# A change to a kernel

A Trainium2 kernel in Tile for eight cores. Each change is traced through the code before it is run; then its result is given, and at the end why.

## The inputs

From the reference program:

~~~python
D_MODEL = 1024
BATCH = 1
SEQ = 512
DEPTH = 1
N_META = 16
BLOCK = 128
N_PAD = BLOCK - N_META
EPS = 1e-6
N_BRANCH = 4
SB_DIM = 64
SB_HEADS = D_MODEL // 128
SB_W = SB_HEADS * SB_DIM
RET_QK = 64
RET_V = 128
RET_HEADS = D_MODEL // 256
RET_QK_W = RET_HEADS * RET_QK
RET_V_W = RET_HEADS * RET_V
RW_DIM = 64
RW_HEADS = D_MODEL // 128
RW_W = RW_HEADS * RW_DIM
RW_W_LORA = 64
RW_A_LORA = 64
RW_V_LORA = 32
RW_G_LORA = 128
RW_IN = 3 * RW_W + RW_W_LORA + RW_A_LORA + RW_G_LORA
RW_LN_EPS = 64e-5
SW_DIM = 64
SW_QH = D_MODEL // 128
SW_KVH = SW_QH // 4
SW_G = SW_QH // SW_KVH
SW_Q_W = SW_QH * SW_DIM
SW_KV_W = SW_KVH * SW_DIM
WINDOW = 128
D_FF = 4 * D_MODEL
IN_SIZES = (SB_W, SB_W, SB_W,
            RET_QK_W, RET_QK_W, RET_V_W, RET_V_W,
            RW_IN,
            SW_Q_W, SW_KV_W, SW_KV_W,
            N_BRANCH * D_MODEL)
N_IN = 3 * SB_W + 2 * RET_QK_W + 2 * RET_V_W + RW_IN + SW_Q_W + 2 * SW_KV_W + N_BRANCH * D_MODEL
~~~

The reference program's inputs, by name, type and shape, before any split over the cores:

~~~text
x: bfloat16 [1, 512, 1024]
meta: bfloat16 [16, 1024]
norm1_g: bfloat16 [1, 1024]
w_in: bfloat16 [1, 1024, 9728]
rw_mu: bfloat16 [1, 1792]
rw_w0: bfloat16 [1, 512]
rw_w2: bfloat16 [1, 64, 512]
rw_a0: bfloat16 [1, 512]
rw_a2: bfloat16 [1, 64, 512]
rw_g2: bfloat16 [1, 128, 512]
rw_kk: bfloat16 [1, 512]
rw_ka: bfloat16 [1, 512]
rw_rk: bfloat16 [1, 8, 64]
rw_ln_g: bfloat16 [1, 512]
rw_ln_b: bfloat16 [1, 512]
rw_v0: bfloat16 [0, 512]
rw_v1: bfloat16 [0, 1024, 32]
rw_v2: bfloat16 [0, 32, 512]
sw_qn_g: bfloat16 [1, 64]
sw_kn_g: bfloat16 [1, 64]
sw_sink: bfloat16 [1, 8]
p_sb: bfloat16 [1, 512, 1024]
p_ret: bfloat16 [1, 512, 1024]
p_rw: bfloat16 [1, 512, 1024]
p_sw: bfloat16 [1, 512, 1024]
w_o: bfloat16 [1, 1024, 1024]
norm2_g: bfloat16 [1, 1024]
w_up: bfloat16 [1, 1024, 4096]
w_down: bfloat16 [1, 4096, 1024]
~~~

## The kernel

This version passes the check below. Parts that the changes do not touch are left out, as marked.

~~~python
from contextlib import contextmanager
import numpy as np
import ml_dtypes
import concourse.bass as bass
import concourse.tile as tile
from concourse import mybir
BF = mybir.dt.bfloat16
F32 = mybir.dt.float32
F16 = mybir.dt.float16
U16 = mybir.dt.uint16
I32 = mybir.dt.int32
A = mybir.AluOpType
AF = mybir.ActivationFunctionType
AX = mybir.AxisListType
ALL8 = ("core_a", "core_b", "hbm")
GROUPS = [list(range(8))]
C0 = -0.5 * float(np.exp(-0.5))
NEG = -1.0e30
def input_shard_spec():
    last = (None, None, ALL8)
    vec = (None, ALL8)
    return {
        "rw_w0": vec, "rw_a0": vec, "rw_kk": vec, "rw_ka": vec, "rw_ln_g": vec, "rw_ln_b": vec,
        "rw_w2": last, "rw_a2": last, "rw_g2": last, "rw_rk": (None, ALL8, None),
        "sw_sink": vec,
        "p_sb": last, "p_ret": last, "p_rw": last, "p_sw": last,
        "w_up": last, "w_down": (None, None, ("core_b", "hbm")),
    }
# ... lines 29 to 67 left out
def build(tc, ins, outs, dbg=None):
# ... lines 69 to 81 left out
    with tc.sbuf_pool(name="sb", bufs=1) as P, tc.psum_pool(name="ps", bufs=1) as PP:
        def sb(shape, dt, name, tag=None, bufs=1):
            return P.tile(shape, dt, name=name, tag=tag or name, bufs=bufs)
        cnt = [0]
        def pair(tag="B"):
            return bank(tag=tag + "0"), bank(tag=tag + "1")
        def bank(dt=F32, tag="bank"):
            cnt[0] += 1
            return PP.tile([128, 512] if dt == F32 else [128, 1024], dt, name=f"pk{cnt[0]}", tag=tag, bufs=2 if tag == "bank" else 1)
        turn = [0]
        def any_bank(dt=F32):
            turn[0] += 1
            return bank(dt, ("bank", "mix", "B0", "B1", "bank", "rwk", "A0", "A1")[turn[0] % 8])
        pinned = [False]
        last = [None]
        def behind(ins, prev):
            tc.add_manual_dep(ins.ins, prev.ins.name, mybir.DependencyInfo(mybir.DependencyClass.NoSync, mybir.DependencyReason.DATA), reason="order")
        def pin(ins):
            if pinned[0]:
                if last[0] is not None:
                    behind(ins, last[0])
                last[0] = ins
            return ins
        def mm(out, lhsT, rhs, start=True, stop=True):
            return pin(nc.tensor.matmul(out, lhsT, rhs, start=start, stop=stop))
        def tp(out, in_, idn):
            return pin(nc.tensor.transpose(out, in_, idn))
        @contextmanager
        def later(n=3000):
            was = pinned[0]
            pinned[0] = False
            with tc.high_priority(offset=-n):
                yield
            pinned[0] = was
        dma = nc.sync.dma_start
        onesb = sb([128, 1], BF, "onesb")
        nc.vector.memset(onesb[:], 1.0)
        warm = sb([128, 1], BF, "warm")
        nc.scalar.activation(warm[:], onesb[:], AF.Tanh)
        wz = sb([128, 512], BF, "wz")
        nc.vector.memset(wz[:], 0.0)
        pwz = bank(tag="mix")
        for i in range(18):
            nc.tensor.matmul(pwz[:], wz[:, 0:128], wz[:], start=True, stop=True)
        X = sb([128, 4, 1024], BF, "X")
        FR = sb([128, 4, 1024], BF, "FR")
        XM = sb([128, 1024], BF, "XM")
        nc.vector.memset(XM[:], 0.0)
        xr = ins["x"][0].rearrange("(b p) d -> p b d", p=128)
        dma(X[:, 0], xr[:, 0])
        dma(XM[112:128, :], ins["meta"][:, :])
        G1B = sb([128, 8], BF, "G1B")
        nc.scalar.dma_start(G1B[:], ins["norm1_g"][0].rearrange("(k p) -> p k", p=128))
        dma(X[:, 1], xr[:, 1])
        CB = sb([128, 640], BF, "CB")
        ident = CB[:, 0:128]
        mask4 = CB[:, 128:640]
        nc.scalar.dma_start(ident, d_cb[:, 0:128])
        dma(X[:, 2], xr[:, 2])
        dma(X[:, 3], xr[:, 3])
        wi = ins["w_in"][0].rearrange("(k p) n -> p k n", p=128)
        WZ = sb([128, 8, 640], BF, "WZ")
        WT = sb([128, 8, 512], BF, "WT")
        WG = sb([128, 8, 4, 128], BF, "WG")
        WV2 = sb([128, 8, 64], BF, "WV2")
        def wseg(dst, off):
            dma(dst, wi[:, :, bass.ds(off, dst.shape[-1])])
        PV = sb([128, 16], BF, "PV")
        PL = sb([128, 16], BF, "PL")
        PF = sb([128, 16], F32, "PF")
        nc.vector.memset(PV[:], 0.0)
        nc.vector.memset(PL[:], 0.0)
        mu = ins["rw_mu"][0]
        def pcol(q, t, c, lo, hi, src):
            q(t[lo:hi, c:c + 1], src.unsqueeze(1))
        sd = nc.scalar.dma_start
        gp = nc.gpsimd.dma_start
        W2X = sb([65, 64], BF, "W2X")
        A2X = sb([128, 64], BF, "A2X")
        pcol(gp, PV, 1, 0, 128, mu[1536:1664])
        pcol(gp, PV, 4, 0, 64, ins["rw_a0"][0])
        pcol(gp, PV, 5, 0, 64, ins["rw_kk"][0])
        pcol(gp, PV, 6, 0, 64, ins["rw_ka"][0])
        sd(W2X[0:64, :], ins["rw_w2"][0])
        sd(W2X[64:65, :], ins["rw_w0"][:, :])
        sd(A2X[64:128, :], ins["rw_a2"][0])
        dma(WZ[:, :, 128:384], wi[:, :, 4608:4864])
        pcol(dma, PV, 0, 0, 64, mu[bass.ds(pid * 64, 64)])
        pcol(dma, PV, 0, 64, 128, mu[bass.ds(pid * 64 + 512, 64)])
        wseg(WZ[:, :, 0:64], pid * 64 + 3072)
        wseg(WZ[:, :, 64:128], pid * 64 + 3584)
        TM = sb([128, 2, 129], F32, "TM")
        dma(TM[:], d_tm[:, :].rearrange("p (a t) -> p a t", a=2))
        CSX = sb([65, 2, 129], BF, "CSX")
        dma(CSX[64:65], d_cs[:, :].rearrange("p (a t) -> p a t", a=2))
        dma(mask4, d_cb[:, 128:640])
        wseg(WT[:, :, 448:512], pid * 64 + 4096)
        BR = sb([128, 4, 64], BF, "BR")
        dma(BR[:, 0], mu[bass.ds(pid * 64 + 1024, 64)].partition_broadcast(128))
        CM = sb([128, 7, 2, 64], U16, "CM")
        dma(CM[:], d_cm[:, :].rearrange("p (l a t) -> p l a t", l=7, a=2))
        wseg(WZ[:, :, 512:576], pid * 64)
        wseg(WZ[:, :, 576:640], pid * 64 + 512)
        wseg(WZ[:, :, 384:448], (pid // 2) * 64 + 1536)
        wseg(WZ[:, :, 448:512], (pid // 2) * 64 + 1792)
        DEC = sb([128, 528], F32, "DEC")
        for q in range(2):
            dma(DEC[64 * q:64 * q + 64, :], d_dec[bass.ds(pid, 1), q, :][0].partition_broadcast(64))
        wseg(WT[:, :, 0:64], pid * 64 + 1024)
        wseg(WT[:, :, 64:128], (pid // 4) * 64 + 5504)
        wseg(WT[:, :, 128:192], pid * 64 + 2048)
        wseg(WT[:, :, 192:256], (pid // 4) * 64 + 5376)
        wseg(WT[:, :, 256:320], pid * 64 + 4864)
        wseg(WT[:, :, 320:384], pid * 64 + 2560)
        RM = sb([128, 8], F32, "RM")
        dma(RM[:], d_rm[bass.ds(pid, 1), :][0].partition_broadcast(128))
        SWB = sb([128, 288], F32, "SWB")
        IDF = sb([128, 128], F16, "IDF")
        dma(IDF[:], d_id[:, :])
        dma(SWB[:], d_bias[bass.ds(pid, 1), :, :][0])
        for b in range(4):
            wseg(WG[:, :, b], pid * 128 + 5632 + 1024 * b)
        PW = sb([128, 2, 8, 128], BF, "PW")
        for p0, j0, n in ((0, 0, "p_sb"), (64, 0, "p_ret"), (64, 1, "p_rw"), (0, 1, "p_sw")):
            dma(PW[p0:p0 + 64, j0], ins[n][0].rearrange("(r p) n -> p r n", p=64))
        XO = sb([64, 1024], BF, "XO")
        dma(XO[:], ins["x"][0, bass.ds(pid * 64, 64), :])
        WU = sb([128, 8, 512], BF, "WU")
        dma(WU[:], ins["w_up"][0].rearrange("(k p) n -> p k n", p=128))
        WD = sb([128, 32, 256], BF, "WD")
        PM = sb([128, 8], F32, "PM")
        mh = sb([128, 16], F32, "mh")
        nc.gpsimd.memset(mh[:], -0.5)
        hT = sb([128, 8, 641], BF, "hT")
        nc.gpsimd.memset(hT[:, :, 0:113], 0.0)
        th = sb([65, 640], BF, "th")
        nc.gpsimd.memset(th[:], 0.0)
        nc.gpsimd.memset(th[64:65, :], 1.0)
        ssx = sb([128, 5], F32, "ssx")
        junk = FR[:, 3]
        rsx = sb([128, 5], F32, "rsx")
        pinned[0] = True
        hc = {}
        pza = zt_ps = None
        hi_ = {}
        def h_stat(c):
            src = XM[:] if c == 0 else X[:, c - 1]
            nc.scalar.activation(junk, src, AF.Square, accum_out=ssx[:, c:c + 1])
            v = nc.gpsimd.tensor_scalar(out=ssx[:, c:c + 1], in0=ssx[:, c:c + 1], scalar1=1.0 / 1024, scalar2=1e-6, op0=A.mult, op1=A.add)
            if c:
                behind(v, pw_[0])
            pw_[0] = nc.gpsimd.tensor_tensor(out=rsx[:, c:c + 1], in0=ssx[:, c:c + 1], in1=mh[:, 0:1], op=A.pow)
            return pw_[0]
        pw_ = [None]
        dve = [None]
        def in_turn(ins):
            if dve[0] is not None:
                behind(ins, dve[0])
            dve[0] = ins
            return ins
        DG = {}
        def h_diag(c):
            D = DG[c] = sb([128, 128], BF, f"diag{c}", f"swt{c}" if c < 4 else "rkp")
            hi_[c] = in_turn(nc.vector.tensor_scalar(out=D[:], in0=ident, scalar1=rsx[:, c:c + 1], scalar2=None, op0=A.mult))
        def h_block(c):
            H = XM[:] if c == 0 else X[:, c - 1]
            D = DG[c]
            n, lo = (16, 112) if c == 0 else (128, 0)
            for q in range(1 if c == 0 else 2):
                ks = range(8) if c == 0 else range(4 * q, 4 * q + 4)
                pt = bank(tag=("bank", "bank")[q] if c % 2 else ("mix", "rwk")[q])
                for i, k in enumerate(ks):
                    mm(pt[:, i * n:i * n + n], H[:, k * 128:(k + 1) * 128], D[:, lo:128])
                t0 = 1 + 128 * c + lo
                if EV[c][q]:
                    for i, k in enumerate(ks):
                        nc.scalar.activation(hT[:, k, t0:t0 + n], pt[:, i * n:i * n + n], AF.Identity, scale=G1[:, k:k + 1])
                else:
                    pv = pt[:, 0:n * len(ks)].rearrange("p (k t) -> p k t", t=n)
                    in_turn(nc.vector.tensor_tensor(out=hT[:, ks[0]:ks[-1] + 1, t0:t0 + n], in0=pv, in1=G1[:, ks[0]:ks[-1] + 1].unsqueeze(2).to_broadcast([128, len(ks), n]), op=A.mult))
        EV = ((0,), (0, 0), (0, 1), (0, 1), (0, 1))
        SEQ = "d0 d1 h0 d2 h1 d3 h2 w0 d4 h3 w1 h4 w2 r0 r1 w3 r2 w4 r3 r4".split()
        G1 = sb([128, 8], F32, "G1")
        nc.gpsimd.tensor_copy(G1[:], G1B[:])
        def z_block(ps, col, c):
            main, meta = ps
            o = meta[:, 0:16] if c == 0 else main[:, 128 * c - 128:128 * c]
            lo, hi = (113, 129) if c == 0 else (128 * c + 1, 128 * c + 129)
            for k in range(8):
                mm(o, WZ[:, k, col:col + 128], hT[:, k, lo:hi], start=(k == 0), stop=(k == 7))
        pwa = pair("A")
        prk = pair("B")
        h_stat(0)
        for step in SEQ:
            c = int(step[1])
            if step[0] == "d":
                if c < 4:
                    lastpow = h_stat(c + 1)
                h_diag(c)
            elif step[0] == "h":
                h_block(c)
            elif step[0] == "w":
                z_block(pwa, 128, c)
            else:
                z_block(prk, 0, c)
        lasth = hi_[4]
        with tc.issue_after(lastpow.ins):
            pcol(gp, PL, 0, 0, 128, mu[1664:1792])
            pcol(gp, PL, 1, 0, 64, ins["rw_rk"][0, 0])
            gp(BR[:, 1], ins["rw_ln_g"][0].partition_broadcast(128))
            gp(BR[:, 2], ins["rw_ln_b"][0].partition_broadcast(128))
            pcol(gp, PL, 2, 0, 64, ins["sw_qn_g"][0])
            pcol(gp, PL, 3, 0, 64, ins["sw_kn_g"][0])
            gp(BR[:, 3, 0:1], ins["sw_sink"][0].partition_broadcast(128))
            G2 = sb([128, 64], BF, "G2")
            gp(G2[:], ins["rw_g2"][0])
            N2 = sb([128, 8], BF, "N2")
            gp(N2[:], ins["norm2_g"][0].rearrange("(k p) -> p k", p=128))
            onesf = sb([128, 528], F32, "onesf")
            nc.gpsimd.memset(onesf[:], 1.0)
            KR = sb([64, 5, 2, 128], BF, "KR")
            BK = sb([64, 5, 2, 128], BF, "BK")
            sqk = sb([64, 640], BF, "sqk")
            rkp = sb([64, 640], BF, "rkp")
            for tt in (KR, BK):
                nc.gpsimd.memset(tt[:, 0, :, 0:112], 0.0)
            nc.gpsimd.memset(sqk[:, 0:112], 0.0)
            nc.gpsimd.memset(rkp[:, 0:112], 0.0)
            T = sb([128, 5, 128], BF, "T")
            TT = sb([128, 5, 128], BF, "TT")
            XS = sb([128, 5, 128], BF, "XS")
            nc.gpsimd.memset(XS[:], 0.0)
            for tt in (T, TT):
                nc.gpsimd.tensor_copy(tt[:], ident.unsqueeze(1).to_broadcast([128, 5, 128]))
        def shift_mix(ps, m, m1, out):
            main, meta = ps
            t = sb([128, 528], F32, f"smt{cnt[0]}", "smt", 2)
            nc.scalar.activation(t[:, 0:16], meta[:, 0:16], AF.Identity, scale=m1)
            nc.scalar.activation(t[:, 16:528], main[:], AF.Identity, scale=m1)
            nc.vector.tensor_copy(out[:, 0:1], t[:, 0:1])
            nc.vector.scalar_tensor_tensor(out=out[:, 1:17], in0=meta[:, 0:16], scalar=m, in1=t[:, 1:17], op0=A.mult, op1=A.add)
            nc.vector.scalar_tensor_tensor(out=out[:, 17:528], in0=main[:, 0:511], scalar=m, in1=t[:, 17:528], op0=A.mult, op1=A.add)
        with tc.issue_after(lasth.ins):
            nc.vector.tensor_copy(PF[:], PV[:])
            nc.vector.tensor_scalar(out=PM[:, 0:3], in0=PF[:, 0:3], scalar1=-1.0, scalar2=1.0, op0=A.mult, op1=A.add)
            nc.vector.tensor_scalar(out=PM[:, 3:5], in0=PF[:, 3:5], scalar1=0.5, scalar2=None, op0=A.mult)
            nc.vector.tensor_scalar(out=PM[:, 5:6], in0=PF[:, 6:7], scalar1=0.5, scalar2=None, op0=A.mult)
            nc.vector.tensor_scalar(out=PM[:, 6:7], in0=PF[:, 6:7], scalar1=-0.5, scalar2=1.0, op0=A.mult, op1=A.add)
            wv2f = sb([128, 64], BF, "wv2f")
            WV1 = sb([128, 8, 64], BF, "WV1")
            nc.vector.tensor_scalar(out=wv2f[:], in0=BR[:, 0], scalar1=-1.0, scalar2=1.0, op0=A.mult, op1=A.add)
            nc.vector.tensor_tensor(out=WV2[:], in0=WT[:, :, 448:512], in1=BR[:, 0].unsqueeze(1).to_broadcast([128, 8, 64]), op=A.mult)
            nc.vector.tensor_tensor(out=WV1[:], in0=WT[:, :, 448:512], in1=wv2f[:].unsqueeze(1).to_broadcast([128, 8, 64]), op=A.mult)
        VR = sb([128, 5, 64], BF, "VR")
        V4 = sb([128, 5, 192], BF, "V4")
        QK = sb([128, 5, 128], F32, "QK")
        QH = sb([128, 5, 128], F16, "QH")
        sbg = sb([128, 4, 64], BF, "sbg")
        tbg = sb([128, 4, 64], F32, "tbg")
        GT = sb([128, 4, 512], BF, "GT")
        YT = sb([128, 2, 512], BF, "YT")
        YP = ((0, 0), (64, 0), (64, 1), (0, 1))
        flipped = {}
        def flip(src, bidx, tag="mix"):
            pt = bank(BF, tag)
            for i in range(4):
                flipped[bidx] = tp(pt[0:64, i * 128:i * 128 + 128], src[:, i], ident)
            p0, j0 = YP[bidx]
            nc.scalar.copy(YT[p0:p0 + 64, j0], pt[0:64, 0:512])
        def rv():
            pv_ = bank()
            for c in range(5):
                for k in range(8):
                    mm(pv_[:, c * 64:c * 64 + 64], hT[:, k, 1 + c * 128:129 + c * 128], WV1[:, k], start=(k == 0), stop=False)
                    if k % 4 == 3:
                        yield
                for k in range(8):
                    mm(pv_[:, c * 64:c * 64 + 64], hT[:, k, c * 128:128 + c * 128], WV2[:, k], start=False, stop=(k == 7))
                    if k % 4 == 3:
                        yield
            nc.scalar.copy(VR[:], pv_[:, 0:320].rearrange("p (c e) -> p c e", c=5))
        def zt(ps, col):
            main, meta = ps
            for k in range(8):
                mm(meta[:, 0:16], WZ[:, k, col:col + 128], hT[:, k, 113:129], start=(k == 0), stop=(k == 7))
            yield
            for k in range(8):
                mm(main[:], WZ[:, k, col:col + 128], hT[:, k, 129:641], start=(k == 0), stop=(k == 7))
                yield
        def tok(c):
            pw = bank()
            n = 384 if c else 256
            for k in range(8):
                mm(pw[:, 0:n], hT[:, k, 1 + c * 128:129 + c * 128], WT[:, k, 0:n], start=(k == 0), stop=(k == 7))
                yield
            m = 128 if c else 64
            nc.scalar.copy(V4[:, c], pw[:, 0:192])
            nc.scalar.copy(QK[:, c, 0:m], pw[:, 192:192 + m])
            if c > 0:
                nc.scalar.activation(tbg[:, c - 1], pw[:, 320:384], AF.Tanh, scale=0.5)
                nc.vector.scalar_tensor_tensor(out=sbg[:, c - 1], in0=tbg[:, c - 1], scalar=1.0, in1=pw[:, 320:384], op0=A.add, op1=A.mult)
        def gate(b):
            pz = bank()
            for k in range(8):
                o = mm(pz[:], WG[:, k, b], hT[:, k, 129:641], start=(k == 0), stop=(k == 7))
                if b == 3 and k in (0, GK):
                    behind(o, flipped[1 if k == 0 else 3])
                yield
            nc.scalar.activation(GT[:, b], pz[:], AF.Tanh, scale=0.5)
        def gather(cc, q, dst, src, pat="R p f -> S p R f"):
            r = cc.sems[q]
            cc.wait_inc(r, cc.remote_dma_broadcast_einops(dst, src, remote_sem=r, repeat=pat), acquire=[dst])
        def a2a(cc, q, dst, src):
            r = cc.sems[q]
            cc.wait_inc(r, cc.remote_dma_broadcast_einops(dst, src, remote_sem=r, rearrange="R p S f -> S p R f"), acquire=[dst])
        cgd = sb([128, 64], BF, "cgd")
        sgm = sb([128, 64], BF, "sgm")
        SG = sb([128, 8, 64], BF, "SG")
        PLF = sb([128, 4], F32, "PLF")
        lg = sb([128, 4, 64], F32, "lg")
        qb = sb([128, 4, 64], F32, "qb")
        zg = sb([128, 65], BF, "zg")
        def rw_gate():
            ps = bank()
            for k in range(8):
                mm(ps[:, 0:65], WZ[:, k, 256:384], hT[:, k, bass.ds(pidt * 64 + 128, 65)], start=(k == 0), stop=(k == 7))
            yield
            nc.scalar.copy(zg[:], ps[:, 0:65])
            with later(LB):
                behind(nc.vector.tensor_copy(PLF[:, 0:1], PL[:, 0:1]), mark[0])
                behind(nc.vector.tensor_scalar(out=PLF[:, 1:2], in0=PL[:, 0:1], scalar1=-1.0, scalar2=1.0, op0=A.mult, op1=A.add), mark[0])
                nc.vector.tensor_scalar(out=cgd[:], in0=zg[:, 1:65], scalar1=PLF[:, 1:2], scalar2=None, op0=A.mult)
                nc.vector.scalar_tensor_tensor(out=cgd[:], in0=zg[:, 0:64], scalar=PLF[:, 0:1], in1=cgd[:], op0=A.mult, op1=A.add)
                nc.scalar.activation(cgd[:], cgd[:], AF.Tanh, scale=0.5)
                nc.gpsimd.tensor_scalar(out=sgm[:], in0=cgd[:], scalar1=0.5, scalar2=0.5, op0=A.mult, op1=A.add)
                with tc.collective(replica_groups=GROUPS, shared_outs=[SG[:]], sems=1) as cc:
                    gather(cc, 0, SG[:], sgm[:])
# ... lines 419 to 433 left out
        SBT = sb([128, 2, 1281], F32, "SBT")
        Am = [sb([128, 640], BF, f"sba{i}") for i in range(4)]
        AT = [sb([128, 640], BF, f"sbt{i}") for i in range(2)]
        def sb_a(i):
            n = 128 * (i + 1)
            m = min(512, 16 + n)
            w, s, a = SBT[:, i % 2, 0:640], SBT[:, i % 2, 640:1281], Am[i]
            nc.gpsimd.memset(a[:, 0:112], 0.0)
            ps = bank(tag="B0")
            q_ = qT[:, 128 + 128 * i:256 + 128 * i]
            mm(ps[:, 0:m], q_, kT[:, 112:112 + m])
            nc.scalar.activation(w[:, 112:112 + m], ps[:, 0:m], AF.Tanh, scale=0.0625)
            if i == 3:
                pm = bank(tag="mix")
                mm(pm[:, 0:16], q_, kT[:, 624:640])
                nc.scalar.activation(w[:, 624:640], pm[:, 0:16], AF.Tanh, scale=0.0625)
            nc.gpsimd.affine_select(out=w[:, n:128 + n], in_=w[:, n:128 + n], pattern=[[-1, 128]], compare_op=A.is_gt, fill=-1.0, base=0, channel_multiplier=1)
            nc.gpsimd.tensor_scalar(out=w[:, 112:128 + n], in0=w[:, 112:128 + n], scalar1=-0.5, scalar2=0.5, op0=A.mult, op1=A.add)
            nc.gpsimd.memset(s[:, 128 + n:129 + n], 1.0)
            hi, init = 128 + n, 1.0
            for lo in ((112 + n) // 2, 112) if i > 1 else (112,):
                nc.vector.tensor_tensor_scan(out=s[:, hi - 1:lo - 1:-1], data0=w[:, hi - 1:lo - 1:-1], data1=onesf[:, 0:hi - lo], initial=init, op0=A.mult, op1=A.mult)
                hi, init = lo, s[:, lo:lo + 1]
            nc.gpsimd.tensor_tensor(out=a[:, 112:128 + n], in0=s[:, 113:129 + n], in1=s[:, 112:128 + n], op=A.subtract)
        def sb_b(i):
            n = 128 * (i + 1)
            a, at = Am[i], AT[i % 2]
            pt = bank(BF, "mix")
            for j in range(i + 2):
                tp(pt[:, j * 128:j * 128 + 128], a[:, j * 128:j * 128 + 128], ident)
            nc.scalar.copy(at[:, 0:128 + n], pt[:, 0:128 + n])
            po = bank(tag="mix")
            for j in range(i + 2):
                mm(po[0:64, 0:128], V4[:, j, 0:64], at[:, j * 128:j * 128 + 128], start=(j == 0), stop=(j == i + 1))
            nc.scalar.copy(YT[0:64, 0, i * 128:i * 128 + 128], po[0:64, 0:128])
        rqk = sb([128, 528], BF, "rqk")
        rkk = sb([64, 528], BF, "rkk")
        RP = sb([128, 5, 512], BF, "RP")
        kpad = sb([64, 128], BF, "kpad")
        ssr = sb([128, 4], F32, "ssr")
        ssr2 = sb([128, 4], F32, "ssr2")
        nwi = sb([128, 4], I32, "nwi")
        nwt = sb([128, 4], F32, "nwt")
        ret_done = [None]
        jk2 = sb([128, 64], BF, "jk2")
        YRE = sb([128, 4, 64], BF, "YRE")
        def ret_a():
            nc.gpsimd.memset(RP[:, 0], 0.0)
            nc.gpsimd.memset(kpad[:], 0.0)
            nc.gpsimd.tensor_copy(kpad[:, 112:128], rkk[:, 0:16])
            for c in range(5):
                q0 = max(c - 1, 0) * 128
                pp_ = bank(tag="B0")
                lhs = kpad[:] if c == 0 else rkk[:, 16 + (c - 1) * 128:16 + c * 128]
                mm(pp_[:, q0:512], lhs, rqk[0:64, 16 + q0:528])
                if c == 0:
                    nc.scalar.copy(RP[:, 0], pp_[:])
                else:
                    nc.vector.tensor_tensor(out=RP[:, c, q0:q0 + 128], in0=pp_[:, q0:q0 + 128], in1=mask4[:, 128:256], op=A.mult)
                    if c < 4:
                        nc.scalar.copy(RP[:, c, q0 + 128:512], pp_[:, q0 + 128:512])
        SSG = sb([128, 8, 4], F32, "SSG")
        SSM = sb([128, 4, 8], F32, "SSM")
        def ret_b():
            pro = bank(tag="B0")
            for i in range(4):
                for c in range(i + 2):
                    mm(pro[:, i * 64:i * 64 + 64], RP[:, c, i * 128:i * 128 + 128], V4[:, c, 128:192], start=(c == 0), stop=(c == i + 1))
            for i in range(4):
                nc.scalar.activation(jk2[:], pro[:, i * 64:i * 64 + 64], AF.Square, accum_out=ssr[:, i:i + 1])
            with tc.collective(replica_groups=GROUPS, shared_outs=[SSG[:]], sems=1) as cc:
                gather(cc, 0, SSG[:], ssr[:])
            return pro
        def ret_c(pro):
            nc.vector.tensor_tensor(out=SSM[:], in0=SSG[:].rearrange("p r i -> p i r"), in1=RM[:].unsqueeze(1).to_broadcast([128, 4, 8]), op=A.mult)
            nc.vector.tensor_reduce(out=ssr2[:], in_=SSM[:], axis=AX.X, op=A.add)
            nc.vector.tensor_scalar(out=ssr2[:], in0=ssr2[:], scalar1=4.0 / 128, scalar2=4e-6, op0=A.mult, op1=A.add)
            nc.vector.tensor_scalar(out=nwi[:], in0=ssr2[:].bitcast(I32), scalar1=1, scalar2=None, op0=A.logical_shift_right)
            nc.vector.tensor_scalar(out=nwi[:], in0=nwi[:], scalar1=-1.0, scalar2=float(0x5F3759DF), op0=A.mult, op1=A.add)
            y = nwi[:].bitcast(F32)
            for _ in range(3):
                nc.vector.tensor_tensor(out=nwt[:], in0=y, in1=y, op=A.mult)
                nc.vector.scalar_tensor_tensor(out=nwt[:], in0=nwt[:], scalar=-0.5, in1=ssr2[:], op0=A.mult, op1=A.mult)
                nc.vector.scalar_tensor_tensor(out=y, in0=nwt[:], scalar=1.5, in1=y, op0=A.add, op1=A.mult)
            for i in range(4):
                ret_done[0] = nc.vector.scalar_tensor_tensor(out=YRE[:, i], in0=pro[:, i * 64:i * 64 + 64], scalar=y[:, i:i + 1], in1=sbg[:, i], op0=A.mult, op1=A.mult)
            flip(YRE, 1, "B0")
        ssq = sb([128, 10], F32, "ssq")
        rqk10 = sb([128, 10], F32, "rqk10")
        gqk = sb([64, 1], F32, "gqk")
        jk3 = sb([128, 64], BF, "jk3")
        sq_ = sb([64, 640], F16, "swq")
        sk_ = sb([64, 640], F16, "swk")
        sm = sb([128, 4, 4], F32, "sm")
        sink32 = sb([128, 1], F32, "sink32")
        L = [sb([128, 288], F32, f"swl{i}") for i in range(4)]
        PN = [sb([128, 288], BF, f"swp{i}") for i in range(4)]
        PT = [sb([128, 384], BF, f"swt{i}") for i in range(4)]
        YSW = sb([128, 4, 64], BF, "YSW")
        ptq = [None]
        def sw_prep(c):
            if c == 0:
                nc.scalar.copy(VM[:], V4[96:128, 0, 64:128])
                nc.gpsimd.tensor_copy(sink32[:], BR[:, 3, 0:1])
                nc.gpsimd.tensor_copy(SWB0[:], SWB[:])
                nc.gpsimd.memset(SWB0[:, 128:256], NEG)
                nc.gpsimd.tensor_tensor(out=gqk[:], in0=PL[0:64, 2:3], in1=PL[0:64, 3:4], op=A.mult)
            na = 2 if c else 1
            cc_ = slice(2 * c, 2 * c + na)
            for a_ in range(na):
                nc.scalar.activation(jk3[:], QK[:, c, 64 * a_:64 * a_ + 64], AF.Square, accum_out=ssq[:, 2 * c + a_:2 * c + a_ + 1])
            nc.gpsimd.tensor_scalar(out=ssq[:, cc_], in0=ssq[:, cc_], scalar1=1.0 / 64, scalar2=1e-6, op0=A.mult, op1=A.add)
            nc.gpsimd.tensor_tensor(out=rqk10[:, cc_], in0=ssq[:, cc_], in1=mh[:, 0:na], op=A.pow)
            w = 64 * na
            nc.gpsimd.tensor_tensor(out=QH[:, c, 0:w].rearrange("p (a e) -> p a e", a=na), in0=QK[:, c, 0:w].rearrange("p (a e) -> p a e", a=na), in1=rqk10[:, cc_].unsqueeze(2).to_broadcast([128, na, 64]), op=A.mult)
            if c == 0:
                ptq[0] = bank(F16, "B1")
            cs = slice(128 * c, 128 * c + 128)
            pt = ptq[0][:, cs]
            tp(pt[0:w], QH[:, c, 0:w], IDF[:])
            nc.vector.tensor_scalar(out=sk_[:, cs], in0=pt[0:64], scalar1=gqk[:], scalar2=0.125, op0=A.mult, op1=A.mult)
            if c:
                nc.scalar.copy(sq_[:, cs], pt[64:128])
        VM = sb([32, 64], BF, "VM")
        SWB0 = sb([128, 288], F32, "SWB0")
        def sw_blocks(i):
            yield 0, 128, slice(128 * (i + 1), 128 * (i + 2)), V4[:, i + 1, 64:128]
            if i:
                yield 128, 128, slice(128 * i, 128 * (i + 1)), V4[:, i, 64:128]
            yield 256, 32, slice(96, 128), VM[:]
        def sw_logits(i):
            ps = bank(tag="A" + str(i % 2))
            l = L[i]
            for o, w, ks, v_ in sw_blocks(max(i, 1)):
                ks = slice(ks.start - 128, ks.stop - 128) if i == 0 and o < 256 else ks
                mm(ps[:, o:o + w], sq_[:, 128 * (i + 1):128 * (i + 2)], sk_[:, ks])
            nc.vector.tensor_tensor_reduce(out=l[:], in0=ps[:, 0:288], in1=(SWB if i else SWB0)[:], scale=1.0, scalar=sink32[:], op0=A.add, op1=A.max, accum_out=sm[:, 0, i:i + 1])
            nc.vector.tensor_scalar(out=sm[:, 1, i:i + 1], in0=sm[:, 0, i:i + 1], scalar1=-1.0, scalar2=None, op0=A.mult)
            nc.scalar.activation(PN[i][:], l[:], AF.Exp, bias=sm[:, 1, i:i + 1], accum_out=sm[:, 2, i:i + 1])
        def sw_out():
            nc.scalar.activation(sm[:, 3], sm[:, 1], AF.Exp, bias=sink32[:])
            pso = bank(tag="B1")
            for i in range(4):
                pt = bank(BF, ("rwk", "A0", "rwk", "A1")[i])
                for o, w, ks, v_ in sw_blocks(i):
                    tp(pt[0:w, o:o + 128], PN[i][:, o:o + w], ident)
                p_ = PT[i]
                n = 256 if i else 128
                nc.scalar.copy(p_[:, 0:n], pt[:, 0:n])
                nc.scalar.copy(p_[0:32, 256:384], pt[0:32, 256:384])
                for o, w, ks, v_ in sw_blocks(i):
                    mm(pso[:, i * 64:i * 64 + 64], p_[0:w, o:o + 128], v_, start=(o == 0), stop=(w == 32))
            first = nc.vector.tensor_tensor(out=sm[:, 2], in0=sm[:, 2], in1=sm[:, 3], op=A.add)
            if ret_done[0] is not None:
                behind(first, ret_done[0])
            nc.vector.reciprocal(sm[:, 2], sm[:, 2])
            mark[0] = nc.vector.tensor_tensor(out=YSW[:], in0=pso[:, 0:256].rearrange("p (c e) -> p c e", c=4), in1=sm[:, 2].unsqueeze(2).to_broadcast([128, 4, 64]), op=A.mult)
            flip(YSW, 3, "A0")
        def filler():
            yield from rv()
            ps = bank(), bank(tag="B1")
            yield from zt(ps, 512)
            nc.scalar.copy(kT[:, 112:128], ps[1][64:128, 0:16])
            nc.scalar.copy(qT[:, 128:640], ps[0][0:64, :])
            nc.scalar.copy(kT[:, 128:640], ps[0][64:128, :])
            yield from rw_gate()
            ps = bank(), bank(tag="B1")
            yield from zt(ps, 384)
            with later(200):
                nc.vector.tensor_tensor(out=rqk[:, 0:16], in0=ps[1][:, 0:16], in1=DEC[:, 0:16], op=A.mult)
                nc.vector.tensor_tensor(out=rqk[:, 16:528], in0=ps[0][:], in1=DEC[:, 16:528], op=A.mult)
                nc.vector.tensor_copy(rkk[:], rqk[64:128, :])
            with later(300):
                ret_a()
            for c in range(5):
                yield from tok(c)
                if c == 0:
                    with later(LB):
                        for i in range(4):
                            sb_a(i)
                with later(LB if c < LC else 0):
                    sw_prep(c)
                    if c > 0:
                        sb_b(c - 1)
            for b in (2, 0, 1, 3)[:1]:
                yield from gate(b)
        LB = 1000
        LC = 4
        F = filler()
        FI = ((3, 4),) * 4 + ((2, 2),) * 3
        GK = 4
        mark = [lasth]
        def fill(n):
            for _ in range(n):
                next(F, None)
        cwa = sb([128, 528], BF, "cwa")
        shift_mix(pwa, PF[:, 1:2], PM[:, 1:2], cwa)
        nc.scalar.activation(th[0:64, 112:640], cwa[0:64, :], AF.Tanh)
        fill(12)
        pw0 = bank(tag="rwk")
        for c in range(5):
            mm(pw0[:, c * 64:c * 64 + 64], th[:, c * 128:c * 128 + 128], W2X[:])
        ts1 = sb([128, 5, 64], F32, "ts1")
        tsf = ts1[:].rearrange("p c e -> p (c e)")
        nc.scalar.activation(tsf, pw0[:, 0:320], AF.Tanh, scale=0.5)
        crk = sb([128, 528], BF, "crk")
        shift_mix(prk, PF[:, 0:1], PM[:, 0:1], crk)
        ck = sb([64, 528], BF, "ck")
        ckk = sb([64, 528], BF, "ckk")
        cr = crk[0:64, :]
        nc.vector.tensor_copy(ck[:], crk[64:128, :])
        nc.vector.tensor_scalar(out=ckk[:], in0=ck[:], scalar1=PF[0:64, 5:6], scalar2=None, op0=A.mult)
        ta = sb([64, 528], BF, "ta")
        ps, pm = pair()
        mm(pm[0:64, 0:16], A2X[64:128, :], cwa[64:128, 0:16])
        mm(ps[0:64, :], A2X[64:128, :], cwa[64:128, 16:528])
        nc.scalar.activation(ta[:, 0:16], pm[0:64, 0:16], AF.Tanh, bias=PM[0:64, 4:5], scale=0.5)
        nc.scalar.activation(ta[:, 16:528], ps[0:64, :], AF.Tanh, bias=PM[0:64, 4:5], scale=0.5)
        fill(4)
        E = sb([64, 6, 129], BF, "E")
        Ei = sb([64, 6, 129], BF, "Ei")
        pD = pair("A")
        for c in range(5):
            o = pD[c // 3][0:64, (c % 3) * 129:(c % 3) * 129 + 129]
            mm(o, th[64:65, 0:64], CSX[64:65, min(c, 1)], start=True, stop=False)
            mm(o, ts1[:, c], TM[:, min(c, 1)], start=False, stop=True)
        for g, n in ((0, 3), (1, 2)):
            for ee, sc in ((E, C0), (Ei, -C0)):
                nc.scalar.activation(ee[:, 3 * g:3 * g + n].rearrange("p c t -> p (c t)"), pD[g][0:64, 0:n * 129], AF.Exp, scale=sc)
        Fc = sb([64, 4], F32, "Fc")
        kka = sb([64, 528], BF, "kka")
        mk = sb([64, 528], BF, "mk")
        kp = sb([64, 528], BF, "kp")
        nc.gpsimd.tensor_tensor(out=sqk[:, 112:640], in0=ckk[:], in1=ckk[:], op=A.mult)
        nc.vector.tensor_scalar(out=mk[:], in0=ta[:], scalar1=PM[0:64, 5:6], scalar2=PM[0:64, 6:7], op0=A.mult, op1=A.add)
        nc.vector.tensor_tensor(out=kp[:], in0=ck[:], in1=mk[:], op=A.mult)
        nc.vector.scalar_tensor_tensor(out=kka[:], in0=ta[:], scalar=1.0, in1=ckk[:], op0=A.add, op1=A.mult)
        fill(8)
        pn = bank(tag="rwk")
        for c in range(5):
            mm(pn[:, c:c + 1], sqk[:, c * 128:(c + 1) * 128], onesb[0:64, :])
        n2 = sb([128, 5], F32, "n2")
        nc.vector.tensor_scalar(out=n2[:], in0=pn[:, 0:5], scalar1=1e-24, scalar2=2.0, op0=A.max, op1=A.mult)
        nc.vector.reciprocal(n2[:], n2[:])
        def segs(dst, src, j, e, sh):
            yield dst[:, 0, j, 112:128], src[:, 0:16], e[:, 0, 112 + sh:128 + sh]
            for c in (1, 3):
                yield dst[:, c:c + 2, j, :], src[:, c * 128 - 112:c * 128 + 144].rearrange("p (c t) -> p c t", c=2), e[:, c:c + 2, sh:128 + sh]
        plan = [list(segs(KR, ckk, 0, E, 0)), list(segs(BK, kka, 0, Ei, 1)), list(segs(KR, cr, 1, E, 1)), list(segs(BK, kp, 1, Ei, 1))]
        for gi in (1, 0, 2):
            for pl in plan:
                o, a, e = pl[gi]
                mark[0] = nc.vector.tensor_tensor(out=o, in0=a, in1=e, op=A.mult)
        fill(3)
        QS = sb([128, 5, 512], BF, "QS")
        QR = sb([128, 5, 256], BF, "QR")
        for c, tag in ((1, "A0"), (2, "A1"), (0, "rwk"), (3, "A0"), (4, "A1")):
            pq = bank(tag=tag)
            fill(1)
            rhs = KR[:, c].rearrange("p a t -> p (a t)")
            mm(pq[:, 0:256], BK[:, c, 0], rhs)
            mm(pq[:, 256:512], BK[:, c, 1], rhs)
            nc.vector.scalar_tensor_tensor(out=QS[:, c, 0:256], in0=pq[:, 0:256], scalar=n2[:, c:c + 1], in1=mask4[:, 0:256], op0=A.mult, op1=A.mult)
            nc.scalar.copy(QR[:, c], pq[:, 256:512])
            with later(300):
                nc.gpsimd.tensor_tensor(out=QS[:, c, 256:512], in0=QR[:, c], in1=mask4[:, 256:512], op=A.mult)
        nc.vector.tensor_tensor(out=Fc[:].unsqueeze(2), in0=E[:, 0:4, 128:129], in1=Ei[:, 1:5, 0:1], op=A.mult)
        KT = sb([128, 5, 64], BF, "KTk")
        BT = sb([128, 5, 64], BF, "BTk")
        RH = sb([128, 5, 128], BF, "RH")
        def key_rows():
            ptk = bank(BF)
            for c in range(5):
                tp(ptk[:, c * 192:c * 192 + 64], KR[:, c, 0], ident[0:64, 0:64])
                tp(ptk[:, c * 192 + 64:c * 192 + 128], BK[:, c, 1], ident[0:64, 0:64])
                tp(ptk[:, c * 192 + 128:c * 192 + 192], BK[:, c, 0], ident[0:64, 0:64])
            pv3 = ptk[:, 0:960].rearrange("p (c j e) -> p c j e", c=5, j=3)
            nc.scalar.copy(RH[:, :, 0:64], pv3[:, :, 0])
            nc.scalar.copy(KT[:], pv3[:, :, 1])
            nc.vector.tensor_tensor(out=BT[:], in0=pv3[:, :, 2], in1=n2[:].unsqueeze(2).to_broadcast([128, 5, 64]), op=A.mult)
        def value_rows():
            pbv = bank()
            for c in range(5):
                mm(pbv[:, c * 64:c * 64 + 64], QS[:, c, 256:384], VR[:, c])
            nc.scalar.copy(RH[:, :, 64:128], pbv[:, 0:320].rearrange("p (c e) -> p c e", c=5))
        pinv = pair("A")
        pit = bank(tag="rwk")
        for lv in range(7):
            b = 1 << lv
            def half(ap, hi):
                return ap.rearrange("p c (n two b) -> p c n two b", two=2, b=b)[:, :, :, hi]
            def cols(ap):
                return ap.rearrange("p (c n b) -> p c n b", n=64 // b, b=b)
            if lv == 0:
                for gi, cs in enumerate(((0, 1, 2), (3, 4))):
                    n = len(cs)
                    c0, c1 = cs[0], cs[-1] + 1
                    px = pinv[gi][:, 0:64 * n]
                    mk_ = [CM[:, lv, k].rearrange("p (n b) -> p n b", b=b).unsqueeze(1).to_broadcast([128, n, 64, 1]) for k in range(2)]
                    for i, c in enumerate(cs):
                        mm(px[:, i * 64:i * 64 + 64], QS[:, c, 0:128], half(T[:, c0:c1], 0)[:, i])
                    nc.vector.copy_predicated(half(TT[:, c0:c1], 1), mk_[1], half(QS[:, c0:c1, 0:128], 1))
                    mark[0] = nc.vector.copy_predicated(half(T[:, c0:c1], 0), mk_[0], cols(px))
                fill(FI[lv][1])
                continue
            g_ = []
            for gi, cs in enumerate(((0, 1, 2) if lv < 4 else (1, 2), (3, 4))):
                n = len(cs)
                c0, c1 = cs[0], cs[-1] + 1
                px = pinv[gi][:, 0:64 * n]
                pyt = pit[:, 192 * gi:192 * gi + 64 * n]
                th_, tth, xsh = half(T[:, c0:c1], 0), half(TT[:, c0:c1], 1), half(XS[:, c0:c1], 0)
                g_.append((cs, px, pyt, th_, tth, xsh))
                for i, c in enumerate(cs):
                    mm(px[:, i * 64:i * 64 + 64], QS[:, c, 0:128], th_[:, i])
                nc.scalar.copy(xsh, cols(px))
            fill(FI[lv][0])
            if lv == 1:
                key_rows()
            if lv == 4:
                value_rows()
            for cs, px, pyt, th_, tth, xsh in g_:
                for i, c in enumerate(cs):
                    mm(px[:, i * 64:i * 64 + 64], TT[:, c], xsh[:, i])
                for i, c in enumerate(cs):
                    mm(pyt[:, i * 64:i * 64 + 64], XS[:, c], tth[:, i])
            for k in range(2):
                for cs, px, pyt, th_, tth, xsh in g_:
                    mk_ = CM[:, lv, k].rearrange("p (n b) -> p n b", b=b).unsqueeze(1).to_broadcast([128, len(cs), 64 // b, b])
                    mark[0] = nc.vector.copy_predicated((th_, tth)[k], mk_, cols((px, pyt)[k]))
            fill(FI[lv][1])
        UN = sb([128, 5, 128], BF, "UN")
# ... lines 766 to 771 left out
        RTP = sb([64, 4, 128], BF, "RTP")
        PHT = sb([64, 3, 64], BF, "PHT")
        GS = sb([64, 4, 64], BF, "GS")
# ... lines 775 to 780 left out
        def state(c):
            o = bank(tag="A1" if c % 2 == 0 else "rwk")[0:64, 0:64]
            if c > 0:
                mm(o, PHT[:, c - 1], GS[:, c - 1], start=True, stop=False)
            mm(o, KT[:, c], VR[:, c], start=(c == 0), stop=False)
            mm(o, BT[:, c], UN[:, c, 64:128], start=False, stop=True)
            nc.vector.tensor_scalar(out=GS[:, c], in0=o, scalar1=Fc[:, c:c + 1], scalar2=None, op0=A.mult)
# ... lines 788 to 796 left out
        YRW = sb([128, 4, 64], BF, "YRW")
# ... lines 798 to 800 left out
        py = bank(tag="rwk")
# ... lines 802 to 834 left out
        YG = [sb([128, 8, 512], BF, "YG0", "X"), sb([128, 8, 512], BF, "YG1", "WT")]
# ... lines 836 to 858 left out
        WO = [sb([128, 4, 1024], BF, f"WO{i}", t) for i, t in enumerate(("FR", "WZ"))]
# ... lines 860 to 863 left out
        def keep_warm(n):
            pz = any_bank()
            for i in range(n):
                mm(pz[:], wz[:, 0:128], wz[:])
        keep_warm(8)
        MG = sb([128, 8, 64], BF, "MG")
        XX = sb([128, 4, 8, 2, 64], BF, "XX", "SBT")
        with tc.collective(replica_groups=GROUPS, shared_outs=[MG[:], XX[:]], sems=5) as cc:
# ... lines 872 to 876 left out
            XTO = sb([128, 512], BF, "XTO", "T")
# ... lines 878 to 882 left out
            for q in range(4):
                po_ = any_bank()
                for m in range(2):
                    for k in range(8):
                        d0 = (q * 2 + m) * 128
                        mm(po_[:, m * 64:m * 64 + 64], WO[k // 4][:, k % 4, d0:d0 + 128], MG[:, k], start=(k == 0), stop=(k == 7))
                hs = slice(q * 128, q * 128 + 128)
                nc.vector.scalar_tensor_tensor(out=X2T[:, hs], in0=po_[:, 0:128], scalar=0.5, in1=XTO[:, hs], op0=A.mult, op1=A.add)
                gather(cc, 1 + q, XX[:, q].rearrange("p r m t -> p r (m t)"), X2T[:, hs])
        U = [sb([128, 2, 8, 256], BF, f"U{j}", t) for j, t in enumerate(("WG", "hT"))]
        rl = sb([128, 2, 512], BF, "rl", "QS")
        UG = [sb([128, 2, 8, 256], BF, f"UG{j}", t) for j, t in enumerate(("X", "WT"))]
        OGt = sb([128, 4, 8, 128], BF, "OGt", "WZ")
        OS = sb([128, 512], BF, "OS", "XS")
        with tc.collective(replica_groups=GROUPS, shared_outs=[g[:] for g in UG] + [OGt[:]], sems=8) as cc:
            keep_warm(1)
            def up(pu, f, q, m):
                k = 2 * q + m
                mm(pu[:], WU[:, k, f * 128:f * 128 + 128], XX[:, q, :, m], start=(k == 0), stop=(k == 7))
# ... lines 902 to 912 left out
            SQX = sb([128, 4, 2, 512], BF, "SQX", "FR")
# ... lines 914 to 919 left out
            XW = sb([128, 512], BF, "XW")
            for j in range(2):
                dma(XW[:, 256 * j:256 * j + 256].rearrange("p (a r b t) -> p a r b t", a=1, r=4, b=1), XX[:, bass.ds(pid % 4, 1), bass.ds((pid // 4) * 4, 4), j:j + 1, :])
            r2 = sb([128, 2], F32, "r2")
            x2t = sb([128, 2, 256], F32, "x2t", "RP")
            def norms():
                pss = any_bank()
                for i in range(2):
                    for k in range(8):
                        mm(pss[:, i:i + 1], SQX[:, k // 2, k % 2, bass.ds((pidt // 4) * 256 + i * 128, 128)], onesb[:], start=(k == 0), stop=(k == 7))
                nc.vector.tensor_scalar(out=r2[:], in0=pss[:, 0:2], scalar1=1.0 / 1024, scalar2=1e-6, op0=A.mult, op1=A.add)
                nc.vector.reciprocal(r2[:], r2[:])
                ptx = any_bank(BF)
                for i in range(2):
                    for j in range(2):
                        tp(ptx[:, i * 256 + j * 128:i * 256 + j * 128 + 128], XW[:, j * 256 + i * 128:j * 256 + i * 128 + 128], ident)
                nc.scalar.copy(x2t[:].rearrange("p i f -> p (i f)"), ptx[:, 0:512])
            def down(pd, i, c, f):
                for r in range(8):
                    mm(pd[:, 0:128], UG[f // 2][:, f % 2, r, i * 128:i * 128 + 128], WD[:, 4 * r + f, c * 128:c * 128 + 128], start=(f == 0 and r == 0), stop=(f == 3 and r == 7))
            for i in range(2):
# ... lines 941 to 948 left out
                for c in range(2):
# ... lines 950 to 952 left out
                    os_ = OS[:, i * 256 + c0:i * 256 + c0 + 128]
                    nc.vector.scalar_tensor_tensor(out=os_, in0=pds[c][:, 0:128], scalar=r2[:, i:i + 1], in1=x2t[:, i, c0:c0 + 128], op0=A.mult, op1=A.add)
                    gather(cc, 4 + 2 * i + c, og[:, :, c], os_)
                for h in range(2):
# ... lines 957 to 961 left out
def kernel(tc, ins, outs):
    build(tc, ins, outs)
~~~

## The check

Each version is built for the chip and then run in the instruction-level simulator with its race detector on. The run must end, and the outputs must be finite and agree with the reference within bounds. A version can fail by a data race, a semaphore race, a deadlock, NaN or inf, wrong values, a read of memory that it has not written, or a refusal by the build. The simulator fills memory that was never written with NaN and refuses most reads of bytes that still belong to an earlier tile. Tile gives a tile its slot at its first write; tiles of one tag take their slots in the order in which the code first writes them, while other ready work may be reordered; a deadlock over slots is found when the kernel is built.

## Change 1, to the kernel above

~~~diff
--- before.py
+++ after.py
@@ -607,7 +607,7 @@
                 ret_a()
             for c in range(5):
                 yield from tok(c)
-                if c == 0:
+                if c == 2:
                     with later(LB):
                         for i in range(4):
                             sb_a(i)
~~~

### Trace

1. One hunk, in `filler()`: the guard of the `sb_a` loop goes from `if c == 0:` to `if c == 2:`. All four `sb_a(i)` calls move two `tok` rounds later. They touch `SBT`, `Am[0..3]` (tags `sba0`..`sba3`), PSUM tags `B0` and `mix`, and they read `qT`, `kT` and `onesf`. No shape, index or semaphore changes, and nothing is added or removed.

2. Where does the generator reach each call? Yields before the first `tok`: `rv` gives 5 x 4 = 20, the first `zt` 1 + 8 = 9, `rw_gate` 1 (its body is partly left out, but the printed part holds one yield), and the second `zt` 9. That makes 39. Each `tok` gives 8. So `tok(0)` holds yields 40 to 47, `tok(1)` 48 to 55 and `tok(2)` 56 to 63. The code after `tok(0)` runs on call 48, after `tok(1)` on call 56, and after `tok(2)` on call 64.

3. Which `fill` makes those calls? Before the inverse: 12 + 4 + 8 + 3 + 5 = 32. Level 0 adds 4 (36), levels 1 to 3 add 7 each (43, 50, 57), and levels 4 to 6 add 4 each (61, 65, 69). Call 56 lies in level 3's second fill, and call 64 in level 5's second fill. So the body after `tok(1)` is traced well before the body after `tok(2)`. No consumer outside the generator alters that order, since it is one Python generator.

4. The body by trips. c = 0: before, `sb_a(0..3)` then `sw_prep(0)`; now only `sw_prep(0)`. c = 1: `sw_prep(1)`, then `if c > 0: sb_b(c - 1)`, which is `sb_b(0)`. c = 2: `sb_a(0..3)`, then `sw_prep(2)` and `sb_b(1)`. c = 4: `sw_prep(4)`, `sb_b(3)`. So `sb_b(1)`, `sb_b(2)` and `sb_b(3)` still follow their `sb_a`, while `sb_b(0)` precedes `sb_a(0)`.

5. What does `sb_b(0)` read? With i = 0, n = 128: `a, at = Am[i], AT[i % 2]`, and for j = 0, 1 `tp(pt[:, j * 128:j * 128 + 128], a[:, j * 128:j * 128 + 128], ident)`. That is columns 0 to 255 of `Am[0]` on 128 partitions, bf16. `pt` is a fresh `mix` bank, so its contents come wholly from these transposes. `at` is then written by `nc.scalar.copy(at[:, 0:128 + n], pt[:, 0:128 + n])`.

6. Does anyone write `Am[0]` before that? The writers are in `sb_a`: `nc.gpsimd.memset(a[:, 0:112], 0.0)` and the closing `tensor_tensor(out=a[:, 112:128 + n], ...)`, which for i = 0 writes columns 112 to 255. Both now come at call 64, against the read at call 56. `Am = [sb([128, 640], BF, f"sba{i}") for i in range(4)]` only declares the tile. No printed line between the declaration and call 56 writes it. The tile has therefore had no first write, and hence no slot of its own, when the transposes take it as an input.

7. Could scheduling rescue it by running `sb_a(0)` first? Dependencies come from access history in traced order. The transposes have no earlier writer to wait on, and the later memset and subtract become write-after-read successors of the transposes. `later(LB)` gives both calls a lowered priority, but priority does not turn a later writer into a producer. So the order is fixed as read, then write.

8. Remaining places: PSUM tags of the moved block. `sb_a` takes `B0` four times and `mix` once for i = 3. `ret_a`, which takes `B0`, is traced before the `tok` loop, so it stays ahead of `sb_a` in either version. Each `B0` bank in `sb_a` is read by its Tanh alone, and the `mix` bank of i = 3 likewise. `sb_b(0)`'s two `mix` banks end in scalar copies. No printed holder of `B0` or `mix` waits on a later `sb_a`, so no slot cycle shows.

9. `SBT` alternates halves by `i % 2`, all four uses inside one run of `sb_a`, unchanged. `XX` takes the `SBT` tag much later. `qT` and `kT` are filled by the copies after the first `zt`, ahead of both positions. `V4[:, 0:2]`, read by `sb_b(0)`, comes from `tok(0)` and `tok(1)`. These close.

10. Weighing: the read of `Am[0][:, 0:256]` before any write is certain on every schedule, and it precedes any consequence such as NaN reaching `YT[0:64, 0, 0:128]`. How the tool words a read of a slotless tile is not printed, but its nature is a read of memory nobody has written. The forecast is failure by that read, met at `sb_b(0)`'s first transpose.

Verdict before the run: it reads memory that it has not written, or goes out of bounds (chance of passing: 3 in 100).

### Result

The version produced NaN or inf.

~~~text
concourse.bass_interp.WorkerFailure: Worker process crashed during simulation: 1 (exit code 1), 2 (exit code 1), 3 (exit code 1), 4 (exit code 1), 5 (exit code 1), 6 (exit code 1), 7 (exit code 1), 8 (exit code 1)
Worker 1 raised bass_rust.NonfiniteError: pk45_931 has 32768 nan elements, 100%
(The other workers' errors are in this exception's `raised`, and on stderr.)
~~~

## Trying a fix

Steps 4 to 6 found this fault. The 32768 elements of `pk45_931` equal 128 x 256, the span `pt[:, 0:256]` that `sb_b(0)` copies after transposing unwritten `Am[0]`. A repair must trace `sb_b(0)` after `sb_a(0)` while the loop stays at `c == 2`.

~~~diff
--- before.py
+++ after.py
@@ -614,5 +614,7 @@
                 with later(LB if c < LC else 0):
                     sw_prep(c)
-                    if c > 0:
+                    if c == 2:
+                        sb_b(0)
+                    if c > 1:
                         sb_b(c - 1)
             for b in (2, 0, 1, 3)[:1]:
~~~

Each `sb_b(i)` now follows its `sb_a(i)`, and each still runs once, so all four 128-column blocks of `YT[0:64, 0]` are written. The two extra `mix` banks at c = 2 are released by scalar copies in turn, and `AT[0]` and `AT[1]` keep their order. `sb_b(3)` was already the last writer. What remains is the late start of the `sb_a` chain against left-out users of `B0` and `mix`, a modest risk. Chance of passing: 90 in 100.

The patched version passed the check.

The run confirms that tracing `sb_b(0)` after the `sb_a` loop in trip c = 2 cures the fault in the simulator; the patched version was not run on a chip. The cause's "must trace" holds for the order, but "stays at `c == 2`" is the change's aim: tracing `sb_a(0)` alone in trip 1 would mend it too.

## Why change 1 failed

The deciding rule is how Tile orders work: dependencies follow traced order, so a writer traced after a reader cannot feed it. In the first kernel `if c == 0:` put the `sb_a` calls one trip ahead of `sb_b(0)`.

On a chip there is harm too (not run): `sb_b(0)` would turn whatever bytes lie in that SBUF into `YT[0:64, 0, 0:128]`, and the weights that `sb_a(0)` computes later are not used by any printed `sb_b`.

The trace in hindsight. Steps 4 to 6 decided it, and the counts hold on recount: 39 yields before `tok(0)`, calls 56 and 64, 32 calls before the inverse and 69 after it.

Step 10 is false in "met at `sb_b(0)`'s first transpose": one transpose writes 128 x 128 = 16384 elements, half of the reported count, so the check likely stopped at the scalar copy that reads both. The verdict is also wrong in kind: it forecast a report of unwritten memory or of bounds, while the run reported the NaN that came from that read. The result settles step 10's doubt about a slotless tile: the build accepted it and simulation began.

Step 2's single yield in `rw_gate` rests partly on left-out lines; the order of the trips does not. The patched version's pass agrees with step 8, which found no slot cycle for the moved `sb_a` calls.

To carry over. When a guard moves a producer call inside a generator loop, write out each trip's calls and check that the first consumer, here `sb_b(c - 1)` at c = 1, still comes after the producer in traced order.
